# A change to a kernel

A Trainium2 kernel in raw Bass. Each change is traced through the code before it is run; then its result is given, and at the end why.

## The inputs

From the reference program:

~~~python
D_MODEL = 1024
BATCH = 1
SEQ = 512
DEPTH = 2
A_HEADS = 4
A_HEAD_DIM = 128
IDX_HEADS = 8
IDX_DIM = 64
TOPK_MAX = 256
Q_BLOCK = 128
B_HEADS = 4
B_HEAD_DIM = 128
CONV_WIDTH = 4
GDN_CHUNK = 64
C_HEADS = 4
C_KEY_DIM = 64
C_VAL_DIM = 128
RET_CHUNK = 64
D_FF = 4 * D_MODEL
ROPE_THETA = 10000.0
EPS = 1e-6
N_BRANCH = 3
A_W = A_HEADS * A_HEAD_DIM
B_W = B_HEADS * B_HEAD_DIM
C_W = C_HEADS * C_VAL_DIM
C_QK = C_HEADS * C_KEY_DIM
IN_WIDTHS = (A_W, A_HEAD_DIM, A_HEAD_DIM, IDX_HEADS * IDX_DIM, IDX_DIM, IDX_HEADS,
             B_W, B_W, B_W, B_HEADS, B_HEADS, B_W,
             C_QK, C_QK, C_W, C_W,
             N_BRANCH * D_MODEL)
IN_WIDTH = sum(IN_WIDTHS)
kernel_name = "hybrid_dsa_gdn_retention_gated_merge"
_drawn_inputs = setup_inputs
def setup_inputs(seed: int = 0) -> dict:
    key = jax.random.key(seed)
    ks = jax.random.split(key, 16)
    f32 = jnp.float32
    def gain(k, width):
        return 1.0 + 0.05 * jax.random.normal(k, (DEPTH, width), f32)
    x = jax.random.normal(ks[0], (BATCH, SEQ, D_MODEL), f32)
    ln_mix_pre = gain(ks[1], D_MODEL)
    w_in = jax.random.normal(ks[2], (DEPTH, D_MODEL, IN_WIDTH), f32) * D_MODEL ** -0.5
    gdn_conv = jax.random.normal(ks[3], (DEPTH, CONV_WIDTH, 3 * B_W), f32) * CONV_WIDTH ** -0.5
    gdn_a_log = jnp.log(jax.random.uniform(ks[4], (DEPTH, B_HEADS), f32, 1.0, 16.0))
    dt_init = jnp.exp(jax.random.uniform(ks[5], (DEPTH, B_HEADS), f32, math.log(1e-3), math.log(1e-1)))
    gdn_dt_bias = dt_init + jnp.log(-jnp.expm1(-dt_init))
    gdn_norm = gain(ks[6], B_HEAD_DIM)
    w_branch = jax.random.normal(ks[7], (DEPTH, A_W + B_W + C_W, D_MODEL), f32) * A_W ** -0.5
    w_out = jax.random.normal(ks[8], (DEPTH, D_MODEL, D_MODEL), f32) * D_MODEL ** -0.5
    ln_mix_post = gain(ks[9], D_MODEL)
    ln_mlp_pre = gain(ks[10], D_MODEL)
    w_up = jax.random.normal(ks[11], (DEPTH, D_MODEL, D_FF), f32) * D_MODEL ** -0.5
    w_down = jax.random.normal(ks[12], (DEPTH, D_FF, D_MODEL), f32) * D_FF ** -0.5
    ln_mlp_post = gain(ks[13], D_MODEL)
    return {"x": x, "ln_mix_pre": ln_mix_pre, "w_in": w_in, "gdn_conv": gdn_conv,
            "gdn_a_log": gdn_a_log, "gdn_dt_bias": gdn_dt_bias, "gdn_norm": gdn_norm,
            "w_branch": w_branch, "w_out": w_out, "ln_mix_post": ln_mix_post,
            "ln_mlp_pre": ln_mlp_pre, "w_up": w_up, "w_down": w_down, "ln_mlp_post": ln_mlp_post}
def setup_inputs(seed=0):
    import zlib
    import numpy as np
    out = dict(_drawn_inputs(seed))
    spreads = {}
    factors = {}
    for name, (base, spread) in spreads.items():
        noise = np.random.default_rng([zlib.crc32(name.encode()), seed]).standard_normal(out[name].shape)
        drawn = base * np.exp(spread * noise) if base else spread * noise
        out[name] = __import__('jax').numpy.asarray(drawn.astype(out[name].dtype))
    for name, factor in factors.items():
        out[name] = (out[name] * factor).astype(out[name].dtype)
    return out
~~~

## The kernel

This version passes the check below. Parts that the changes do not touch are left out, as marked.

~~~python
from contextlib import ExitStack
import numpy as np
import concourse.bass as bass
from concourse import mybir
F32 = mybir.dt.float32
F32R = mybir.dt.float32r
ALU = mybir.AluOpType
ACT = mybir.ActivationFunctionType
AX = mybir.AxisListType
P = 128
D = 1024
S = 512
DEPTH = 2
KT = D // P
ST = S // P
H = 4
# ... lines 17 to 19 left out
FF = 4 * D
EPS = 1e-6
# ... lines 22 to 27 left out
NMISC = IH + 2 * H
GROUPS = 2
FG = FF // P // GROUPS
TOPS = 4
PER_GROUP = 2 * FG
ROTS = 14
# ... lines 34 to 41 stand in the diff
NTAB = _at
PAR = {}
_at = 0
for _name, _w in (("gmix", KT), ("gmlp", KT), ("conv", CONVS * CW), ("gnorm", 1), ("alog", H), ("dtb", H)):
# ... lines 46 to 69 left out
    for name, half in (("swapA", 64), ("swapH", 32)):
# ... lines 71 to 82 left out
def schedule():
# ... lines 84 to 101 left out
    slab = 2.6
# ... lines 103 to 125 left out
            attention += [("soft", t), ("attend", t)]
    attention += [("split", "C", h) for h in range(H)]
# ... lines 128 to 134 stand in the diff
    dense += merges("A", 4)
    after = {("ret", 0): [("cv", 3)], ("fin_sq", "C", 0): [("cg", 3)], ("index", 1): [("turn", 8), ("ret", H - 1)],
# ... lines 137 to 142 left out
    last = [("fin_sq", "B", h) for h in range(H)] + [("fin", "B", h) for h in range(H)]
    after["fin_sq", "B", 0] = [("z", H - 1)]
    dense = [s for d in dense for s in ([d] if d[0] == "split" else [("half", *d), d])]
# ... lines 146 to 159 left out
        at = ready(i)
# ... lines 161 to 210 left out
    for half in range(2):
# ... lines 212 to 216 left out
SLAB_OF, HOLDS = slab_plan()
NSLAB = len(HOLDS)
SL_MLP = SLAB_OF["group0", 0]
def bank_plan():
    uses, last, turn, done = {}, [None] * 4, 0, 0
    def use(name, bank=None):
        nonlocal turn, done
        if bank is None:
            bank = turn % 3
            turn += 1
        if name[0] not in ("ro", "ao"):
            done += 1
        uses[name] = (bank, done, last[bank])
        last[bank] = name
    for s in ORDER:
# ... lines 232 to 266 left out
        elif k == "soft":
            for i in range(H):
                use(("as", s[1], i))
        elif k == "attend":
# ... lines 271 to 280 stand in the diff
    def use(name, signals):
        uses[name] = len(drain)
        drain.extend(signals)
    for s in ORDER:
# ... lines 285 to 302 left out
        elif k == "merge":
            n = 8 * "AB".index(s[1]) + 2 * s[2]
            use(s, [("gy", KT + n + 1), ("gy", KT + n + 2)])
# ... lines 306 to 313 stand in the diff
    with ExitStack() as ctx:
        def sb(name, shape, dt=F32, where=ctx):
            return where.enter_context(nc.sbuf_tensor(name, shape, dt))
        sems = {}
        def sem(name):
# ... lines 319 to 325 stand in the diff
        a_lo = sb("a_lo", [P, KT, S], F32R)
        raw = sb("raw", [P, 2, SLAB])
        w_hi = sb("w_hi", [P, 2, SLAB], F32R)
        w_lo = sb("w_lo", [P, 2, SLAB], F32R)
        wide = sb("wide", [P, ST, D])
        wt = wide[:].rearrange("p t (a s) -> p (t a) s", a=2)
        gt = sb("gt", [P, 4, S])
        small = sb("small", [P, 512])
# ... lines 334 to 361 left out
            f_hi = sb("f_hi", [P, FG, S], F32R, where=mlp)
            f_lo = sb("f_lo", [P, FG, S], F32R, where=mlp)
            post2 = sb("post2", [P, D], where=mlp)
        psD = [ctx.enter_context(nc.psum_tensor(f"psD{i}", [P, S], F32)) for i in range(4)]
        psM = [ctx.enter_context(nc.psum_tensor(f"psM{i}", [P, S], F32)) for i in range(4)]
        def T(name, i=0, w=None):
            a, n = TAB[name]
            w = w or n
            return tabs[:, a + i * w:a + (i + 1) * w]
# ... lines 371 to 377 stand in the diff
        gg, beta, gc = small[:, 160:176], small[:, 176:192], small[:, 192:208]
        ea, bhalf, b1 = small[:, 208:212], small[:, 212:228], small[:, 228:244]
        glast, gdif, egl, egc, kps = (small[:, 244 + 4 * i:248 + 4 * i] for i in range(5))
        mx8 = small[:, 264:272]
# ... lines 382 to 387 stand in the diff
            B[n] = xw[:, i, :]
# ... lines 389 to 394 left out
        def cut(n):
            return slice(n * P, (n + 1) * P)
# ... lines 397 to 410 left out
        def drained(name):
# ... lines 412 to 469 left out
        def mid(eng, name):
            if name[0] == "ro":
                eng.wait_ge(sem("ret_pv"), ST * name[1] + ST)
            elif name[0] == "ao":
# ... lines 474 to 479 stand in the diff
        def dbank(step, i=0):
# ... lines 481 to 491 stand in the diff
                def _(sp):
                    def load(i, s):
                        sp.dma_start(raw[:, s, :], ws[bass.ds(layer * NSLAB + i, 1)].rearrange("a p n -> (a p) n")) \
                            .then_inc(sem(f"raw_in{s}"), 16)
                    for s in range(2):
                        load(s, s)
                    with sp.Fori(1, NSLAB // 2) as it:
# ... lines 499 to 504 stand in the diff
                        pool.wait_ge(sem(f"raw_in{s}"), turn * 16 + 16)
                        pool.tensor_tensor(w_hi[:, s, 0:1], raw[:, s, 0:1], T("ones")[:, 0:1], ALU.mult)
                        pool.tensor_scalar(w_hi[:, s, 1:], raw[:, s, 1:], 1.0, 1.0, ALU.mult, ALU.mult) \
                            .then_inc(sem("w_hi"), 1)
# ... lines 509 to 520 stand in the diff
                        pe.matmul(out, lhi, rhi, start=start, stop=False)
                        pe.matmul(out, lhi, rlo, start=False, stop=False)
                        return pe.matmul(out, llo, rhi, start=False, stop=stop)
                    def tslab(out, s, ka_=KT, off=0, step=P, y=False, n=P, ks=None):
                        ins = None
                        hi, lo = (y_hi, y_lo) if y else (a_hi, a_lo)
                        for k in ks or range(ka_):
                            c = slice(k * step + off, k * step + off + n)
                            ins = passes(out, w_hi[:, s, c], w_lo[:, s, c], hi[:, k, :], lo[:, k, :],
                                         k == 0, k == ka_ - 1)
                        return ins
                    def nslab(outs, s, k0, ks, n, first, last, hi=a_hi, lo=a_lo, ts=range(ST)):
                        ins = None
                        for t in ts:
                            for k in range(ks):
                                c = slice(k * (SLAB // ks), k * (SLAB // ks) + n)
                                ins = passes(outs[t], hi[:, k0 + k, cut(t)], lo[:, k0 + k, cut(t)],
                                             w_hi[:, s, c], w_lo[:, s, c],
                                             first and k == 0, last and k == ks - 1)
                        return ins
                    def slab_in(step, i=0):
                        pe.wait_ge(sem("split"), SLAB_OF[step, i] + 1)
                        return SLAB_OF[step, i] % 2
                    def bank(u):
                        if u >= 4:
                            pe.wait_ge(sem(DRAIN[u - 4][0]), DRAIN[u - 4][1])
                        return psD[u % 4]
                    def done(ins):
                        ins.then_inc(sem("slab_done"), 1)
                    def small_bank(name):
                        b, _, before = MID[name]
                        if before is not None:
                            for s, v in drained(before):
                                pe.wait_ge(sem(s), v)
                        return psM[b]
                    def small_done(ins):
                        ins.then_inc(sem("small_done"), 1)
                    def by_heads(name, lhs, rhs):
                        ps = small_bank(name)
                        for h in range(H):
                            ins = pe.matmul(ps[:, cut(h)], lhs(h), rhs(h), start=True, stop=True)
                        small_done(ins)
                    def turn_heads(name, src):
                        ps = small_bank(name)
# ... lines 565 to 579 stand in the diff
                        if step in halved:
                            done(tslab(psD[DENSE[step] % 4][:, :], SLAB_OF[step, 0] % 2, ks=range(KT // 2, KT)))
                        else:
                            done(tslab(bank(DENSE[step])[:, :], slab_in(step)))
                    def half(*step):
# ... lines 585 to 596 left out
                    def misc_turn():
                        pe.wait_ge(sem("misc_T"), 1)
                        ps = small_bank(("misc_turn",))
                        for t in range(ST):
                            ins = pe.transpose(ps[:, t * NMISC:(t + 1) * NMISC], B["AT"][0:NMISC, cut(t)],
# ... lines 602 to 607 stand in the diff
                    def va_():
# ... lines 609 to 614 left out
                    def turn(r):
                        pe.wait_ge(sem("rot_copy"), r + 1)
                        ps = small_bank(("turn", r))
# ... lines 618 to 623 stand in the diff
                    def cv_tiles(i, ts):
                        u = DENSE["cv", 0]
                        outs = {t: (bank(u + t) if i == 0 else psD[(u + t) % 4])[:, :] for t in ts}
# ... lines 627 to 708 left out
                    def index(tb):
                        pe.wait_ge(sem("rot_done"), 9)
                        for i in range(IH):
                            hp = slice(64 * (i % 2), 64 * (i % 2) + 64)
                            ps = small_bank(("il", tb, i))
                            small_done(pe.matmul(ps[:, 0:(tb + 1) * P], iq[hp, i // 2, cut(tb)],
                                                 ik[hp, 0:(tb + 1) * P], start=True, stop=True))
# ... lines 716 to 757 left out
                    for kind, *args in ORDER:
                        if kind in steps:
# ... lines 760 to 788 stand in the diff
                                else:
                                    pe.wait_ge(sem("relu2"), g * FG + (FG - 3 + t))
                            for i in range(FG // 2):
# ... lines 792 to 826 stand in the diff
                        act.wait_ge(sem("conv"), j + 1)
# ... lines 828 to 874 left out
                    def decay(n):
                        ps = mid(act, ("gb", n))
                        if n:
# ... lines 878 to 885 stand in the diff
                        act.wait_ge(sem("glast"), n + 1)
                        sig(act.activation(egc, gc[:, n * H:(n + 1) * H], ACT.Exp), "esm")
# ... lines 888 to 902 left out
                    def index(tb):
                        for i in range(IH):
                            ps = mid(act, ("il", tb, i))
                            q = IH * (tb - 1) + i
                            if q >= 2:
                                act.wait_ge(sem("score"), 9 * (tb - 1) + i - 1 if i >= 2 else 9 * (tb - 1))
                            sig(act.activation(rl[:, i % 2, 0:(tb + 1) * P], ps[:, 0:(tb + 1) * P], ACT.Relu,
                                               scale=0.125), "relu")
# ... lines 911 to 965 left out
                    def mgate(br, n):
# ... lines 967 to 970 left out
                        if n >= 4:
                            act.wait_ge(sem("gy"), KT + n - 3)
# ... lines 973 to 979 left out
                    for kind, *args in ORDER:
                        if kind in steps:
                            steps[kind](*args)
# ... lines 983 to 989 stand in the diff
                    slab(act, ("merge", "B", 3))
                    act.preload_act_table_set("natural_log_exp_and_others")
# ... lines 992 to 1008 stand in the diff
                        .then_inc(sem("gain2_in"), 16)
                    with act.Fori(0, GROUPS) as g:
                        act.wait_ge(sem("slab_done"), g * PER_GROUP + SL_MLP)
                        with act.Fori(0, FG // 4) as it:
                            for i in range(4):
                                act.wait_ge(sem("relu2"), g * FG + it * 4 + (i + 1))
                                act.copy(f_hi[:, bass.ds(it * 4 + i, 1), :].rearrange("p a s -> p (a s)"),
# ... lines 1016 to 1048 stand in the diff
                        cw = par_("conv")[:, CW * j:CW * j + CW]
                        sig(dve.tensor_scalar(dst, ps[:, :], cw[:, CW - 1:CW], None, ALU.mult), "tap")
                        for d in range(1, CW):
                            own("tap")
                            ins = dve.scalar_tensor_tensor(out=dst[:, d:], in0=ps[:, 0:S - d],
# ... lines 1054 to 1083 left out
                    def gcum():
                        ps = mid(dve, ("gcum",))
# ... lines 1086 to 1091 stand in the diff
                        ps = mid(dve, ("turn", r))
                        sig(dve.tensor_tensor(m2, ps[:, :], T("sin" + kind), ALU.mult), "rot_sin")
# ... lines 1094 to 1105 left out
                            sig(dve.tensor_tensor(rp[:, i % 2, 0:w], ps[:, 0:w], T("decay", h, S)[:, 0:w],
                                                  ALU.mult), "ret_p")
# ... lines 1108 to 1196 left out
                        sig(dve.tensor_tensor(sc[:, cut(tb)], sc[:, cut(tb)], T("maskadd"), ALU.add), "score")
# ... lines 1198 to 1207 left out
                            sig(dve.tensor_tensor(negb[:, w], work[:, w], sc[:, w], ALU.is_equal), "kept")
# ... lines 1209 to 1245 left out
                    def swish(kind, h):
                        dst = (gt if kind == "cg" else oc)[:, h, :]
                        dve.wait_ge(sem(kind + "_t"), h + 1)
# ... lines 1249 to 1279 left out
                    for kind, *args in ORDER:
                        if kind in steps:
                            steps[kind](*args)
                        elif kind in ("cg", "z"):
                            swish(kind, *args)
                    for k in range(KT):
# ... lines 1286 to 1345 stand in the diff
    matrices = {"in": w_in, "branch": a["w_branch"][i], "out": a["w_out"][i], "up": a["w_up"][i],
                "down": a["w_down"][i],
# ... lines 1348 to 1350 left out
    for to, (name, k0, ks, c0, n) in zip(slabs, HOLDS):
# ... lines 1352 to 1368 left out
    post = np.stack([np.concatenate([np.broadcast_to(a["ln_mix_post"][i], (P, D)),
                                     np.broadcast_to(a["ln_mlp_post"][i], (P, D))], 1) for i in range(DEPTH)])
# ... lines 1371 to 1378 left out
~~~

## The check

Each version is built for the chip and then run in the instruction-level simulator with its race detector on. The run must end, and the outputs must be finite and agree with the reference within bounds. A version can fail by a data race, a semaphore race, a deadlock, NaN or inf, wrong values, a read of memory that it has not written, or a refusal by the build. The simulator fills memory that was never written with NaN and refuses most reads of bytes that still belong to an earlier tile.

## Change 1, to the kernel above

~~~diff
--- before.py
+++ after.py
@@ -34,8 +34,8 @@
 CONVS = 3 * H
 TAB = {}
 _at = 0
-for _name, _w in (("cosA", S), ("sinA", S), ("cosI", S), ("sinI", S), ("cosR", S), ("sinR", S), ("decay", H * S),
-                  ("ident", P), ("ones", P), ("tri", P), ("swapA", P), ("swapH", P), ("maskadd", P),
+for _name, _w in (("ident", P), ("ones", P), ("cosA", S), ("sinA", S), ("cosI", S), ("sinI", S), ("cosR", S), ("sinR", S), ("decay", H * S),
+                  ("tri", P), ("swapA", P), ("swapH", P), ("maskadd", P),
                   ("level", 7 * P)):
     TAB[_name] = (_at, _w)
     _at += _w
@@ -128,7 +128,7 @@
     dense = [("cv", i) for i in range(4)] + [("rot", r) for r in range(5, ROTS)] + [("cg", h) for h in range(H)]
     dense += [("gate", "C", n) for n in range(KT)]
     dense += [("mgate", "A", n) for n in range(4)] + [("mergeC", j) for j in range(4)]
-    dense += [("z", h) for h in range(H)] + [("split", "A", h) for h in range(H)]
+    dense += [("split", "A", h) for h in range(H)] + [("z", h) for h in range(H)]
     def merges(b, early):
         return [s for j in range(4) for s in [("mgate", b, n) for n in (2 * j, 2 * j + 1) if n >= early] +
                 [("merge", b, j)]]
@@ -271,10 +271,11 @@
             use(("ao", s[1]), 3)
             for m in range(s[1] + 1):
                 use(("pt", s[1], m))
+    before_out = list(last)
     for i in range(KT):
-        use(("h2T", i), i % 4)
-    return uses, last
-MID, MID_LAST = bank_plan()
+        use(("h2T", i), 3)
+    return uses, before_out
+MID, BEFORE_OUT = bank_plan()
 FIN = {(_b, _h): 4 * _i + _h + 1 for _i, _b in enumerate("CB") for _h in range(H)}
 def dense_plan():
     uses, drain = {}, []
@@ -306,8 +307,7 @@
         elif k == "mgate":
             use(s, [("gtanh", 8 * "AB".index(s[1]) + s[2] + 1)])
     assert len(drain) % 4 == 0
-    for half in range(2):
-        use(f"out{half}", [("mix_out", ST * half + t + 1) for t in range(ST)])
+    use("out1", [("gained", ST + t + 1) for t in range(ST)])
     return uses, drain
 DENSE, DRAIN = dense_plan()
 def build(nc, ws, par, post, tab, x_in, out):
@@ -319,7 +319,7 @@
             if name not in sems:
                 sems[name] = ctx.enter_context(nc.semaphore(name))
             return sems[name]
-        x_state = nc.dram_tensor("x_state", (P, ST * D), F32, kind="Internal").ap()
+        kept = {n: ctx.enter_context(nc.semaphore(n)) for n in ("basics_in", "tables_in", "x_saved")}
         tabs = sb("tabs", [P, NTAB])
         pars = sb("pars", [P, NPAR])
         a_hi = sb("a_hi", [P, KT, S], F32R)
@@ -371,7 +371,6 @@
         def par_(name):
             a, n = PAR[name]
             return pars[:, a:a + n]
-        ssq, lnv, rstd = small[:, 0:4], small[:, 4:8], small[:, 8:12]
         iw = small[:, 16:48]
         ab, nab, bb_ = small[:, 48:64], small[:, 64:80], small[:, 80:96]
         e1, l1, eb, sp = small[:, 96:112], small[:, 112:128], small[:, 128:144], small[:, 144:160]
@@ -382,6 +381,59 @@
         rmax, nmax, rsum, rinv = (small[:, 272 + 4 * i:276 + 4 * i] for i in range(4))
         bneg = small[:, 288:289]
         ghalf = small[:, 289:290]
+        def norm_cols(norm, t):
+            at = 296 + 28 * ("post_mix", "pre_mlp", "post_mlp", "pre_mix").index(norm) + 7 * t
+            return [small[:, at + i:at + i + 1] for i in range(7)]
+        def act_norm(act, sig, own, run=""):
+            def squares(norm, t, part, src):
+                if "any_sq" in sig.seen:
+                    own(sig.seen["any_sq"])
+                n = src.shape[-1] // S
+                sq = gt[:, 0:n, :].rearrange("p a s -> p (a s)")
+                sig(act.activation(sq, src, ACT.Square, accum_out=norm_cols(norm, t)[part]), "sq_" + norm + run)
+                sig.seen["any_sq"] = "sq_" + norm + run
+            def root(norm, t, parts):
+                cols = norm_cols(norm, t)
+                if parts == 2:
+                    act.wait_ge(sem("sum_" + norm + run), t + 1)
+                else:
+                    own("sq_" + norm + run)
+                v = cols[2 if parts == 2 else 0]
+                sig(act.activation(cols[5], v, ACT.Ln, scale=1.0 / D, bias=EPS), "ln_" + norm + run)
+                own("ln_" + norm + run)
+                sig(act.activation(cols[4], cols[5], ACT.Exp, scale=-0.5), "r_" + norm + run)
+            return squares, root
+        def dve_norm(dve, sig, own, run=""):
+            def total(norm, t):
+                cols = norm_cols(norm, t)
+                dve.wait_ge(sem("sq_" + norm + run), ST + t + 1)
+                sig(dve.tensor_tensor(cols[2], cols[0], cols[1], ALU.add), "sum_" + norm + run)
+            def rstd(norm, t, parts):
+                cols = norm_cols(norm, t)
+                dve.wait_ge(sem("r_" + norm + run), t + 1)
+                v = cols[2 if parts == 2 else 0]
+                sig(dve.tensor_scalar(cols[3], v, -0.5 / D, -0.5 * EPS, ALU.mult, ALU.add), "n1" + run)
+                own("n1" + run)
+                sig(dve.scalar_tensor_tensor(out=cols[5], in0=cols[4], scalar=cols[3], in1=cols[4],
+                                             op0=ALU.mult, op1=ALU.mult), "n2" + run)
+                own("n2" + run)
+                sig(dve.scalar_tensor_tensor(out=cols[6], in0=cols[5], scalar=1.5, in1=cols[4],
+                                             op0=ALU.add, op1=ALU.mult), "rstd" + run)
+                own("rstd" + run)
+                return cols[6]
+            def diagonal(norm, t):
+                r = rstd(norm, t, 1)
+                sig(dve.tensor_scalar(wide[:, t, 0:P], T("ident"), r, None, ALU.mult), "diag_" + norm + run)
+            return total, rstd, diagonal
+        def signals(eng):
+            seen = {}
+            def sig(ins, name):
+                seen[name] = seen.get(name, 0) + 1
+                ins.then_inc(sem(name), 1)
+            def own(name):
+                eng.wait_ge(sem(name), seen[name])
+            sig.seen = seen
+            return seen, sig, own
         names = ["gtri", "bI", "E", "MT", "AT", "Kp", "Kpp", "vb", "qs", "X"]
         B = {n: bw[:, i, :] for i, n in enumerate(names)}
         for i, n in enumerate(["XT", "CT", "P1", "wTn", "vn", "eg", "St", "tmp"]):
@@ -474,6 +526,8 @@
                 eng.wait_ge(sem("att_pv"), (name[1] + 1) * (name[1] + 2) // 2)
             else:
                 eng.wait_ge(sem("small_done"), MID[name][1])
+            if name[0] == "h2T":
+                return (psM + psD)[name[1]]
             return psM[MID[name][0]]
         def slab(eng, step, i=0):
             eng.wait_ge(sem("slab_done"), SLAB_OF[step, i] + 1)
@@ -481,11 +535,31 @@
             return psD[(DENSE[step] + i) % 4]
         with nc.Block() as block:
             @block.sync
-            def _(sp_):
-                sp_.dma_start(tabs[:], tab).then_inc(sem("tables_in"), 16)
-                sp_.dma_start(x[:], x_in.rearrange("p (t d) -> p t d", t=ST)).then_inc(sem("x_in"), 16)
-                sp_.wait_ge(sem("tables_in"), 16)
-                sp_.wait_ge(sem("x_in"), 16)
+            def _(sp):
+                basics = 2 * P
+                sp.dma_start(tabs[:, 0:basics], tab[:, 0:basics]).then_inc(kept["basics_in"], 16)
+                for t in range(ST):
+                    sp.dma_start(x[:, t, :], x_in[:, t * D:(t + 1) * D]).then_inc(sem(f"x_in{t}"), 16)
+                sp.dma_start(tabs[:, basics:], tab[:, basics:]).then_inc(kept["tables_in"], 16)
+                for t in range(ST):
+                    sp.dma_start(out[:, t * D:(t + 1) * D], x_in[:, t * D:(t + 1) * D]) \
+                        .then_inc(kept["x_saved"], 16)
+            @block.scalar
+            def _(act):
+                seen, sig, own = signals(act)
+                squares, root = act_norm(act, sig, own, "_first")
+                act.preload_act_table_set("natural_log_exp_and_others")
+                for t in range(ST):
+                    act.wait_ge(sem(f"x_in{t}"), 16)
+                    squares("pre_mix", t, 0, x[:, t, :])
+                    root("pre_mix", t, 1)
+            @block.vector
+            def _(dve):
+                seen, sig, own = signals(dve)
+                total, rstd, diagonal = dve_norm(dve, sig, own, "_first")
+                dve.wait_ge(kept["basics_in"], 16)
+                for t in range(ST):
+                    diagonal("pre_mix", t)
         with nc.Fori(0, DEPTH) as layer:
             with nc.Block() as block:
                 @block.sync
@@ -499,6 +573,9 @@
                         for s in range(2):
                             sp.wait_ge(sem("split"), it * 2 + (s - 1))
                             load(it * 2 + s, s)
+                    for t in range(ST):
+                        sp.wait_ge(sem("x2"), t + 1)
+                        sp.dma_start(out[:, t * D:(t + 1) * D], x[:, t, :]).then_inc(kept["x_saved"], 16)
                 @block.gpsimd
                 def _(pool):
                     def split(i, s, turn):
@@ -509,12 +586,20 @@
                         pool.wait_ge(sem("w_hi"), i + 1)
                         pool.tensor_tensor(w_lo[:, s, :], raw[:, s, :], w_hi[:, s, :].bitcast(F32), ALU.subtract) \
                             .then_inc(sem("split"), 1)
+                    pool.wait_ge(kept["basics_in"], 16)
                     for s in range(2):
                         split(s, s, 0)
                     with pool.Fori(1, NSLAB // 2) as it:
                         for s in range(2):
                             pool.wait_ge(sem("slab_done"), it * 2 + (s - 1))
                             split(it * 2 + s, s, it)
+                    pool.wait_ge(sem("gain2_in"), 16)
+                    for half in range(2):
+                        for t in range(ST):
+                            pool.wait_ge(sem("sq_post_mlp"), ST * half + t + 1)
+                            w = wide[:, t, half * S:(half + 1) * S]
+                            pool.tensor_tensor(w, w, post2[:, half * S:(half + 1) * S], ALU.mult) \
+                                .then_inc(sem("gained2"), 1)
                 @block.tensor
                 def _(pe):
                     def passes(out, lhi, llo, rhi, rlo, start, stop):
@@ -565,15 +650,14 @@
                         for h in range(H):
                             ins = pe.transpose(ps[:, cut(h)], src(h), T("ident"))
                         small_done(ins)
-                    def activation_T(which):
+                    def scaled_T(ps, t, k):
+                        return pe.matmul(ps[:, cut(t)], x[:, t, cut(k)], wide[:, t, 0:P], start=True, stop=True)
+                    def norm():
                         for k in range(KT):
-                            ps = small_bank((which, k))
+                            ps = small_bank(("hT", k))
                             for t in range(ST):
-                                ins = pe.transpose(ps[:, cut(t)], wide[:, t, cut(k)], T("ident"))
+                                ins = scaled_T(ps, t, k)
                             small_done(ins)
-                    def norm():
-                        pe.wait_ge(sem("scaled"), ST)
-                        activation_T("hT")
                         pe.wait_ge(sem("a_lo"), KT)
                     halved = set()
                     def dense_T(step):
@@ -602,6 +686,7 @@
                                                T("ident")[0:NMISC, 0:NMISC])
                         small_done(ins)
                     def gcum():
+                        pe.wait_ge(kept["tables_in"], 16)
                         pe.wait_ge(sem("g"), 1)
                         ps = small_bank(("gcum",))
                         small_done(pe.matmul(ps[:, 0:ST * H], T("tri"), gg, start=True, stop=True))
@@ -618,6 +703,8 @@
                         small_done(pe.matmul(ps[:, :], T("swapA" if r >= 9 else "swapH"), wt[:, r % 2, :],
                                              start=True, stop=True))
                     def unit(j):
+                        if j == 0:
+                            pe.wait_ge(kept["tables_in"], 16)
                         pe.wait_ge(sem("unit_sq"), j + 1)
                         ps = small_bank(("unit", j))
                         small_done(pe.matmul(ps[:, :], T("ones"), wt[:, 6 + j % 2, :], start=True, stop=True))
@@ -760,29 +847,53 @@
                             steps[kind](*args)
                         elif kind in ("cg", "z", "gate", "mgate"):
                             dense_T((kind, *args))
-                    for half in range(2):
-                        u = DENSE[f"out{half}"]
-                        outs = [bank(u + t)[:, :] for t in range(ST)]
-                        for i in range(4):
-                            if half == 0:
-                                pe.wait_ge(sem("a_lo"), KT + 2 * i + 2)
-                            s = slab_in(f"out{half}", i)
-                            done(nslab(outs, s, 2 * i, 2, S, i == 0, i == 3))
-                    pe.wait_ge(sem("scaled"), 2 * ST)
-                    activation_T("h2T")
-                    pe.wait_ge(sem("a_lo"), 3 * KT)
+                    for i in range(4):
+                        if i == 0:
+                            for b in range(4):
+                                for name, v in drained(BEFORE_OUT[b]):
+                                    pe.wait_ge(sem(name), v)
+                        pe.wait_ge(sem("a_lo"), KT + 2 * i + 2)
+                        done(nslab([psM[t][:, :] for t in range(ST)], slab_in("out0", i), 2 * i, 2, S, i == 0, i == 3))
+                    outs = [bank(DENSE["out1"] + t)[:, :] for t in range(ST)]
+                    assert DENSE["out1"] % 4 == 0
+                    for i in range(3):
+                        done(nslab(outs, slab_in("out1", i), 2 * i, 2, S, i == 0, False))
+                    s = slab_in("out1", 3)
+                    for t in range(ST):
+                        ins = nslab(outs, s, 6, 2, S, False, True, ts=[t])
+                        if t < ST - 1:
+                            ins.then_inc(sem("out_tile"), 1)
+                    done(ins)
+                    pe.wait_ge(sem("gained"), ST)
+                    for t in range(ST - 1):
+                        pe.wait_ge(sem("diag_pre_mlp"), t + 1)
+                        for k in range(4):
+                            scaled_T(psM[k], t, k)
+                    pe.wait_ge(sem("gained"), 2 * ST)
+                    for t in range(ST - 1):
+                        for k in range(4, KT):
+                            scaled_T(psD[k - 4], t, k)
+                    pe.wait_ge(sem("diag_pre_mlp"), ST)
+                    for k in range(KT):
+                        small_done(scaled_T((psM + psD)[k], ST - 1, k))
                     with pe.Fori(0, GROUPS) as g:
                         for i in range(4):
                             pe.wait_ge(sem("split"), g * PER_GROUP + (SL_MLP + i + 1))
                             pe.wait_ge(sem(f"hid_free{i}"), g + 1)
-                            done(tslab(psD[i][:, :], i % 2))
+                            if i == 0:
+                                for k in range(KT):
+                                    pe.wait_ge(sem("a_lo"), 2 * KT + k + 1)
+                                    ins = tslab(psM[0][:, :], 0, ks=[k])
+                                done(ins)
+                            else:
+                                done(tslab(psM[i][:, :], i % 2))
                         with pe.Fori(1, FG // 4) as it:
                             for i in range(4):
                                 pe.wait_ge(sem("split"), g * PER_GROUP + it * 4 + (SL_MLP + i + 1))
                                 pe.wait_ge(sem("relu2"), g * FG + it * 4 + (i - 3))
-                                done(tslab(psD[i][:, :], i % 2))
+                                done(tslab(psM[i][:, :], i % 2))
                         for half in range(2):
-                            outs = [(psM if half == 0 else psD)[t][:, :] for t in range(ST)]
+                            outs = [(psD if half == 0 else psM)[t][:, :] for t in range(ST)]
                             for t in range(ST):
                                 if half == 0:
                                     pe.wait_ge(sem(f"acc_free{t}"), g + 1)
@@ -792,35 +903,23 @@
                                 if half == 0:
                                     pe.wait_ge(sem("f_lo"), g * FG + (2 * i + 2))
                                 pe.wait_ge(sem("split"), g * PER_GROUP + (SL_MLP + FG + 8 * half + i + 1))
-                                done(nslab(outs, i % 2, 2 * i, 2, S, i == 0, i == FG // 2 - 1, hi=f_hi, lo=f_lo))
+                                for t in range(ST):
+                                    ins = nslab(outs, i % 2, 2 * i, 2, S, i == 0, i == FG // 2 - 1, hi=f_hi, lo=f_lo,
+                                                ts=[t])
+                                    if half == 1 and i == FG // 2 - 1 and t < ST - 1:
+                                        ins.then_inc(sem("down_tile"), 1)
+                                done(ins)
                 @block.scalar
                 def _(act):
-                    seen = {}
-                    def sig(ins, name):
-                        seen[name] = seen.get(name, 0) + 1
-                        ins.then_inc(sem(name), 1)
-                    def own(name):
-                        act.wait_ge(sem(name), seen[name])
-                    def rms_rows(src, wait):
-                        for t in range(ST):
-                            wait(t)
-                            if seen.get("sq", 0) >= 1:
-                                own("sq")
-                            sig(act.activation(gt[:, 2 * (t % 2):2 * (t % 2) + 2, :].rearrange("p a s -> p (a s)"),
-                                               src[:, t, :], ACT.Square, accum_out=ssq[:, t:t + 1]), "sq")
-                        own("sq")
-                        sig(act.activation(lnv, ssq, ACT.Ln, scale=1.0 / D, bias=EPS), "rln")
-                        own("rln")
-                        sig(act.activation(rstd, lnv, ACT.Exp, scale=-0.5), "rstd")
+                    seen, sig, own = signals(act)
+                    squares, root = act_norm(act, sig, own)
                     def hi_T(which, gen, gain):
                         for k in range(KT):
                             ps = mid(act, (which, k))
                             sig(act.activation(a_hi[:, k, :], ps[:, :], ACT.Copy, scale=gain[:, k:k + 1]), "a_hi")
                     act.dma_start(pars[:], par[bass.ds(layer, 1)].rearrange("a p n -> (a p) n")) \
                         .then_inc(sem("pars_in"), 16)
-                    act.dma_start(x_state, x[:].rearrange("p t d -> p (t d)")).then_inc(sem("x_saved"), 16)
                     def norm():
-                        rms_rows(x, lambda t: None)
                         act.wait_ge(sem("pars_in"), 16)
                         hi_T("hT", 0, par_("gmix"))
                     def silu(j):
@@ -878,8 +977,8 @@
                             act.wait_ge(sem("St"), n)
                             act.wait_ge(sem("qs"), n)
                         else:
-                            act.wait_ge(sem("x_saved"), 16)
-                            act.wait_ge(sem("scaled"), ST)
+                            act.wait_ge(kept["x_saved"], layer * (16 * ST) + 16 * ST)
+                            mid(act, ("hT", KT - 1))
                         sig(act.activation(B["eg"], ps[:, :], ACT.Exp), "eg")
                         act.wait_ge(sem("emin"), n + 1)
                         sig(act.activation(B["E"], B["E"], ACT.Exp), "E")
@@ -983,7 +1082,7 @@
                         elif kind in ("cg", "z"):
                             swish(kind, *args)
                         if kind == "split" and args == ["B", H - 1]:
-                            act.dma_start(x[:].rearrange("p t d -> p (t d)"), x_state).then_inc(sem("x_back"), 16)
+                            act.dma_start(x[:].rearrange("p t d -> p (t d)"), out).then_inc(sem("x_back"), 16)
                             act.dma_start(pg[:, 0:2, :].rearrange("p a s -> p (a s)"),
                                           post[bass.ds(layer, 1)].rearrange("a p n -> (a p) n")[:, 0:D]) \
                                 .then_inc(sem("gain_in"), 16)
@@ -992,17 +1091,22 @@
                     for k in range(KT):
                         act.wait_ge(sem("merged"), KT + k + 1)
                         sig(act.mul(a_hi[:, k, :], wt[:, k, :], 0.5), "a_hi")
-                    for half in range(2):
-                        slab(act, f"out{half}", 3)
-                        if half == 0:
-                            act.wait_ge(sem("a_lo"), 2 * KT)
-                        for t in range(ST):
-                            sig(act.copy(wide[:, t, half * S:(half + 1) * S],
-                                         psD[(DENSE[f"out{half}"] + t) % 4][:, :]), "mix_out")
-                    own("mix_out")
-                    rms_rows(wide, lambda t: None)
-                    act.wait_ge(sem("mix_out"), 8)
-                    rms_rows(x, lambda t: act.wait_ge(sem("x1"), t + 1))
+                    slab(act, "out0", 3)
+                    for t in range(ST):
+                        squares("post_mix", t, 0, psM[t][:, :])
+                    act.wait_ge(sem("a_lo"), 2 * KT)
+                    for t in range(ST + 1):
+                        if t < ST:
+                            if t < ST - 1:
+                                act.wait_ge(sem("out_tile"), t + 1)
+                            else:
+                                slab(act, "out1", 3)
+                            squares("post_mix", t, 1, psD[t][:, :])
+                            root("post_mix", t, 2)
+                        if t:
+                            act.wait_ge(sem("x1"), t)
+                            squares("pre_mlp", t - 1, 0, x[:, t - 1, :])
+                            root("pre_mlp", t - 1, 1)
                     hi_T("h2T", 2, par_("gmlp"))
                     act.wait_ge(sem("x1"), ST)
                     act.dma_start(post2[:], post[bass.ds(layer, 1)].rearrange("a p n -> (a p) n")[:, D:2 * D]) \
@@ -1016,33 +1120,32 @@
                                          gt[:, i, :]).then_inc(sem("f_hi"), 1)
                     for t in range(ST):
                         act.wait_ge(sem(f"acc_free{t}"), GROUPS + 1)
-                        act.wait_ge(sem(f"hid_free{t}"), GROUPS + 1)
-                    rms_rows(wide, lambda t: None)
+                        squares("post_mlp", t, 0, wide[:, t, 0:S])
+                    for t in range(ST + 1):
+                        if t < ST:
+                            act.wait_ge(sem(f"hid_free{t}"), GROUPS + 1)
+                            squares("post_mlp", t, 1, wide[:, t, S:D])
+                            root("post_mlp", t, 2)
+                        if t:
+                            act.wait_ge(sem("x2"), t)
+                            squares("pre_mix", t - 1, 0, x[:, t - 1, :])
+                            root("pre_mix", t - 1, 1)
                 @block.vector
                 def _(dve):
-                    seen = {}
-                    def sig(ins, name):
-                        seen[name] = seen.get(name, 0) + 1
-                        ins.then_inc(sem(name), 1)
-                    def own(name):
-                        dve.wait_ge(sem(name), seen[name])
+                    seen, sig, own = signals(dve)
+                    total, rstd, diagonal = dve_norm(dve, sig, own)
                     def f32(ap):
                         return ap.bitcast(F32)
-                    def norm_rows(gen):
-                        dve.wait_ge(sem("rstd"), gen)
-                        for t in range(ST):
-                            sig(dve.tensor_scalar(wide[:, t, :], x[:, t, :], rstd[:, t:t + 1], None, ALU.mult), "scaled")
-                    def lo_T(which, gen, gain):
-                        for k in range(KT):
-                            dve.wait_ge(sem("a_hi"), gen * KT + k + 1)
-                            ps = psM[MID[which, k][0]]
-                            sig(dve.scalar_tensor_tensor(out=a_lo[:, k, :], in0=ps[:, :], scalar=gain[:, k:k + 1],
-                                                         in1=f32(a_hi[:, k, :]), op0=ALU.mult, op1=ALU.subtract), "a_lo")
+                    def lo_tile(which, gen, k, gain):
+                        dve.wait_ge(sem("a_hi"), gen * KT + k + 1)
+                        ps = mid(dve, (which, k))
+                        sig(dve.scalar_tensor_tensor(out=a_lo[:, k, :], in0=ps[:, :], scalar=gain[:, k:k + 1],
+                                                     in1=f32(a_hi[:, k, :]), op0=ALU.mult, op1=ALU.subtract), "a_lo")
                     def norm():
-                        norm_rows(1)
                         dve.wait_ge(sem("pars_in"), 16)
                         sig(dve.tensor_scalar(ghalf, par_("gnorm"), 0.5, None, ALU.mult), "ghalf")
-                        lo_T("hT", 0, par_("gmix"))
+                        for k in range(KT):
+                            lo_tile("hT", 0, k, par_("gmix"))
                     def conv(j):
                         slab(dve, ("conv", j))
                         ps, dst = dbank(("conv", j)), qkv[:, j, :]
@@ -1086,6 +1189,8 @@
                         sig(dve.tensor_copy(gc, ps[:, 0:ST * H]), "gc")
                     def turn(r):
                         dst, kind = rot_dest(r)
+                        if r == 0:
+                            dve.wait_ge(kept["tables_in"], 16)
                         dve.wait_ge(sem("rot_copy"), r + 1)
                         m1, m2 = wt[:, 2 + r % 2, :], wt[:, 4 + r % 2, :]
                         sig(dve.tensor_tensor(m1, wt[:, r % 2, :], T("cos" + kind), ALU.mult), "rot_cos")
@@ -1286,60 +1391,90 @@
                         dve.wait_ge(sem("a_hi"), KT + k + 1)
                         sig(dve.scalar_tensor_tensor(out=a_lo[:, k, :], in0=wt[:, k, :], scalar=0.5,
                                                      in1=f32(a_hi[:, k, :]), op0=ALU.mult, op1=ALU.subtract), "a_lo")
-                    def residual(gen, gain):
-                        dve.wait_ge(sem("rstd"), gen)
-                        for t in range(ST):
-                            sig(dve.scalar_tensor_tensor(out=wide[:, t, :], in0=wide[:, t, :], scalar=rstd[:, t:t + 1],
-                                                         in1=gain, op0=ALU.mult, op1=ALU.mult), "post")
-                            own("post")
-                            sig(dve.tensor_tensor(x[:, t, :], x[:, t, :], wide[:, t, :], ALU.add), "x1")
+                    gain = pg[:, 0:2, :].rearrange("p a s -> p (a s)")
                     dve.wait_ge(sem("x_back"), 16)
                     dve.wait_ge(sem("gain_in"), 16)
-                    residual(2, pg[:, 0:2, :].rearrange("p a s -> p (a s)"))
-                    own("x1")
-                    norm_rows(3)
-                    lo_T("h2T", 2, par_("gmlp"))
+                    def gained(t, half):
+                        dve.wait_ge(sem("sq_post_mix"), ST * half + t + 1)
+                        w = slice(half * S, (half + 1) * S)
+                        sig(dve.tensor_tensor(wide[:, t, w], (psM, psD)[half][t][:, :], gain[:, w], ALU.mult), "gained")
+                    for t in range(ST):
+                        gained(t, 0)
+                    for t in range(ST + 1):
+                        if t < ST:
+                            total("post_mix", t)
+                            gained(t, 1)
+                            r = rstd("post_mix", t, 2)
+                            own("gained")
+                            sig(dve.scalar_tensor_tensor(out=x[:, t, :], in0=wide[:, t, :], scalar=r, in1=x[:, t, :],
+                                                         op0=ALU.mult, op1=ALU.add), "x1")
+                        if t:
+                            own("x1")
+                            diagonal("pre_mlp", t - 1)
+                    for k in range(KT):
+                        lo_tile("h2T", 2, k, par_("gmlp"))
+                        if k < 4:
+                            own("a_lo")
+                            dve.sem_inc(sem(f"hid_free{k}"), 1)
+                    own("a_lo")
+                    for t in range(ST):
+                        dve.sem_inc(sem(f"acc_free{t}"), 1)
                     mid(dve, ("h2T", KT - 1))
                     sig(dve.memset(wide[:], 0.0), "zeroed")
-                    dve.wait_ge(sem("mix_out"), 8)
-                    for t in range(ST):
-                        dve.sem_inc(sem(f"hid_free{t}"), 1)
-                        dve.sem_inc(sem(f"acc_free{t}"), 1)
                     own("zeroed")
-                    with dve.Fori(0, GROUPS) as g:
+                    def hidden(g):
                         with dve.Fori(0, FG // 4) as it:
                             for i in range(4):
-                                dve.wait_ge(sem("slab_done"), g * PER_GROUP + it * 4 + (SL_MLP + i + 1))
-                                dve.tensor_scalar(gt[:, i, :], psD[i][:, :], 0.0, None, ALU.max) \
+                                dve.wait_ge(sem("slab_done"), it * 4 + g * PER_GROUP + (SL_MLP + i + 1))
+                                dve.tensor_scalar(gt[:, i, :], psM[i][:, :], 0.0, None, ALU.max) \
                                     .then_inc(sem("relu1"), 1)
-                                dve.wait_ge(sem("relu1"), g * FG + it * 4 + (i + 1))
-                                dve.tensor_tensor(gt[:, i, :], gt[:, i, :], psD[i][:, :], ALU.mult) \
+                                dve.wait_ge(sem("relu1"), it * 4 + g * FG + (i + 1))
+                                dve.tensor_tensor(gt[:, i, :], gt[:, i, :], psM[i][:, :], ALU.mult) \
                                     .then_inc(sem("relu2"), 1)
-                                dve.wait_ge(sem("f_hi"), g * FG + it * 4 + (i + 1))
+                                dve.wait_ge(sem("f_hi"), it * 4 + g * FG + (i + 1))
                                 dve.tensor_tensor(f_lo[:, bass.ds(it * 4 + i, 1), :].rearrange("p a s -> p (a s)"),
                                                   gt[:, i, :],
                                                   f32(f_hi[:, bass.ds(it * 4 + i, 1), :].rearrange("p a s -> p (a s)")),
                                                   ALU.subtract).then_inc(sem("f_lo"), 1)
-                        for half in range(2):
-                            dve.wait_ge(sem("slab_done"), g * PER_GROUP + (SL_MLP + FG + 8 * half + 8))
-                            for t in range(ST):
-                                w = wide[:, t, half * S:(half + 1) * S]
-                                ps = (psM if half == 0 else psD)[t]
-                                dve.tensor_tensor(w, w, ps[:, :], ALU.add) \
-                                    .then_inc(sem(f"acc_free{t}" if half == 0 else f"hid_free{t}"), 1)
+                    def add_half0(g):
+                        dve.wait_ge(sem("slab_done"), g * PER_GROUP + (SL_MLP + FG + 8))
+                        for t in range(ST):
+                            w = wide[:, t, 0:S]
+                            dve.tensor_tensor(w, w, psD[t][:, :], ALU.add).then_inc(sem(f"acc_free{t}"), 1)
+                    def add_half1(g, t):
+                        if t < ST - 1:
+                            dve.wait_ge(sem("down_tile"), g * (ST - 1) + (t + 1))
+                        else:
+                            dve.wait_ge(sem("slab_done"), g * PER_GROUP + (SL_MLP + PER_GROUP))
+                        w = wide[:, t, S:D]
+                        dve.tensor_tensor(w, w, psM[t][:, :], ALU.add).then_inc(sem(f"hid_free{t}"), 1)
+                    with dve.Fori(0, GROUPS - 1) as g:
+                        hidden(g)
+                        add_half0(g)
+                        for t in range(ST):
+                            add_half1(g, t)
                         for t in range(ST):
                             dve.wait_ge(sem(f"acc_free{t}"), g + 2)
                             dve.wait_ge(sem(f"hid_free{t}"), g + 2)
-                    dve.wait_ge(sem("gain2_in"), 16)
-                    residual(4, post2[:])
-                    own("x1")
+                    hidden(GROUPS - 1)
+                    add_half0(GROUPS - 1)
+                    for t in range(ST + 1):
+                        if t < ST:
+                            add_half1(GROUPS - 1, t)
+                            total("post_mlp", t)
+                            r = rstd("post_mlp", t, 2)
+                            dve.wait_ge(sem("gained2"), ST + t + 1)
+                            sig(dve.scalar_tensor_tensor(out=x[:, t, :], in0=wide[:, t, :], scalar=r, in1=x[:, t, :],
+                                                         op0=ALU.mult, op1=ALU.add), "x2")
+                        if t:
+                            own("x2")
+                            diagonal("pre_mix", t - 1)
             ids = [s.num for s in sems.values()]
             nc.all_engine_barrier(sems_to_clear=range(min(ids), max(ids) + 1))
         with nc.Block() as block:
             @block.sync
-            def _(sp_):
-                sp_.dma_start(out.rearrange("p (t d) -> p t d", t=ST), x[:]).then_inc(sem("x_out"), 16)
-                sp_.wait_ge(sem("x_out"), 16)
+            def _(sp):
+                sp.wait_ge(kept["x_saved"], 16 * ST * (DEPTH + 1))
 def lay_out(i, a):
     f = np.float32
     w_in = a["w_in"][i]
~~~

### Trace

1. Hunks in order.
- TAB: ident and ones move to columns 0..255.
- dense order: split A now precedes z.
- bank_plan: h2T entries all go to bank 3; `BEFORE_OUT` is the snapshot of last users.
- dense_plan: only out1 remains, drained by `gained`.
- kept semaphores replace `x_state`; out becomes the save area.
- norm helpers: columns small 296..407.
- mid: h2T k maps to `(psM + psD)[k]`.
- First block: split DMAs, norm on ACT and DVE.
- Sync: four x to out DMAs. Pool: basics wait, `gained2`.
- PE: diagonal matmuls, tables waits, out0 in psM, out1 in psD, MLP banks swapped, `out_tile`, `down_tile`.
- ACT and DVE: per-tile norms, x1/x2, unrolled last group.
- Final block waits on x_saved.

2. Kept counts. Before the loop four DMAs give x_saved 64. `layer * (16 * ST) + 16 * ST` is 64 at layer 0 and 128 at layer 1, after four more saves. The final wait is 16*4*3 = 192. Each value needs every DMA issued so far, so no partial count meets it. The kept semaphores are made before any `sem(...)`, so they are outside the ids from min to max if numbers are handed out in order. The clear is `range(min(ids), max(ids) + 1)`.

3. Is x overwritten while a save DMA reads it? xw aliases x. ACT waits for x_saved and for `mid(act, ("hT", KT - 1))` before writing `B["eg"]`; the latter covers PE's new reads of x. DVE passes all eight `lo_tile("hT", ...)`, each with its small_done wait. Out is rewritten only after x2, which follows x_back on DVE, so the DRAM reload is finished too. Closed.

4. Norm columns. at = 296 + 84 + 21, plus 6, gives 407 of 512. Root with one part waits for its own square, then Ln, then Exp. DVE waits `r_` before reusing cols[5]. Arithmetic: cols[3] = -0.5(m+eps), cols[5] = cols[3]·r², cols[6] = (1.5+cols[5])·r, one Newton step, with own waits between. The Trainium skill warns that a scalar operand written by the preceding Vector op is stale without a wait; `own("n1" + run)`, `own("n2" + run)` and `own("rstd" + run)` supply them.

5. Diagonal matmul. lhsT is x[tokens, 128 features], rhs is diag(r); the output is feature by token, scaled by r: the same as transposing the scaled row. Four column slices of a bank each use start=True. The Trainium skill's PSUM page says a start clears bits over the bank, not data; nothing accumulates, so earlier slices stay.

6. Diagonals crossing a block end: the first DVE block's last `diag_pre_mix_first` has no consumer wait, and PE reads wide in the next block. Likewise `diag_pre_mix` at the end of a layer, just before the clear. Does the boundary order them? The old code let DVE's final x write be followed by ACT's read in the next layer across the same boundary, but it had `own("x1")` first. The new last diagonal has no such own. The order rests on the block exit and `all_engine_barrier` waiting for completion, whose bodies are not printed. A barrier that also clears semaphores would have to drain engines to be usable; this remains the open risk.

7. out0 and out1. At i=0 PE waits for drained users of all four psM banks. Its last a_lo wait is 8+6+2 = 16. ACT squares psM[t] after slab out0,3; DVE `gained` waits sq_post_mix t+1, so ACT and DVE never read one bank together. Half 1 counts run 5..8, matching `ST * half + t + 1`. out_tile gives 1, 2, 3 and tile 3 uses slab_done. The assert keeps out1 on psD[t].
The gained product overwrites wide, which was wt. Its last readers made a_hi and a_lo, both finished before slab out0,3. gt is free by the same chain.

8. Interlock of the two five-trip loops. t=0: ACT square, then root waits sum 1; DVE total gives it, then x1=1. t=1: ACT does square and root for tile 1, then waits x1≥1; DVE does x1 tile 1, then diagonal(0) waits r_pre_mlp≥1, which ACT reaches without needing that diagonal. t=4: ACT waits x1≥4, DVE diagonal(3) waits r 4. No cycle. The diagonal overwrites wide after own("x1").

9. h2T. PE waits gained 4 before psM and 8 before psD; all eight banks get tiles 0..2, then tile 3 with small_done per k. The plan adds one per h2T name, so counts agree. DVE waits a_hi 16+k+1 before the same bank. hid_free k rises after a_lo k for k<4; acc_free after all eight. The wide memset follows small_done of h2T 7.

10. MLP. Group 0 i=0: PE waits a_lo 17..24 and accumulates psM[0], start at k=0, stop at k=7. The hidden middle trip, it=2, waits relu2 at 8+i-3. Down half 0 needs acc_free g+1 (1, then 2); half 1 needs relu2 13..16 plus g*16. down_tile per group is 3: waits 1..3, then 4..6. The last slab_done is g*32+SL_MLP+32. Group 1 psM needs hid_free 2, from group 0's adds. The unrolled last group passes a plain integer g, and `it*4 + ...` leads with the loop value.

11. Tail. ACT waits acc_free 3 (1+2). Pool multiplies half 0 after sq 1..4 and half 1 after 5..8; DVE's x2 waits gained2 4+t+1. Pool waits gain2_in, and works on SBUF only. Sync saves tile t after x2; the later diagonal touches wide, not x. No wait returns to an earlier engine in a circle.

12. Tables. Pool waits basics; the first DVE block waits basics. PE gcum and unit(0) wait tables; DVE turn(0) waits. PE's turn uses swapH or swapA with no own table wait. Is gcum or unit(0) earlier in ORDER? The schedule lines are left out. The wait in unit, which itself reads only ones, suits an early step covering later ones. DVE consumers of gcum inherit the order.

13. z after split A: z reads a_hi/a_lo; split bodies and their waits are left out. ORDER, SLAB_OF and DENSE are all rebuilt from the same list; drain totals are unchanged except out0, and both asserts guard alignment.

14. Weighing: no printed line yields a fault. The riskiest new access is PE's read of the diagonal across the block boundary, then PE's first swap read. ACT/DVE reads of one PSUM bank close on `dve.wait_ge(sem("sq_post_mix"), ST * half + t + 1)`. The forecast is a pass, with a data race as the likeliest alternative.

Verdict before the run: it passes the check (chance of passing: 73 in 100).

### Result

The version passed the check.

## Why change 1 passed

A near version failed with a data race:

~~~text
RaceCondition: Single-core race (core 0)
READ(small) without proper synchronization with prior op WRITE(small) which is DVE instruction #606, but this READ is only synchronized with DVE instructions through #604.
Prior Instruction I-6517 : DVE TensorScalarPtr wait:S[r_post_mix]>=1 out=[dt.float32@small_set+299:[[512, 128], [1, 1]]] in=[dt.float32@small_set+298:[[512, 128], [1, 1]], -0.00048828125, -0.0000005] op0=AluOpType.mult reverse0=False op1=AluOpType.add reverse1=False apply_transpose=False is_tensor_scalar_addr=False is_scalar_tensor_tensor=False is_tensor_tensor_scan=False negate_second_output=False  update:S[n1]++1
[cut]
~~~

From that version to this one:

~~~diff
--- before.py
+++ after.py
@@ -413,12 +413,12 @@
                 dve.wait_ge(sem("r_" + norm + run), t + 1)
                 v = cols[2 if parts == 2 else 0]
-                sig(dve.tensor_scalar(cols[3], v, -0.5 / D, -0.5 * EPS, ALU.mult, ALU.add), "n1")
-                own("n1")
+                sig(dve.tensor_scalar(cols[3], v, -0.5 / D, -0.5 * EPS, ALU.mult, ALU.add), "n1" + run)
+                own("n1" + run)
                 sig(dve.scalar_tensor_tensor(out=cols[5], in0=cols[4], scalar=cols[3], in1=cols[4],
-                                             op0=ALU.mult, op1=ALU.mult), "n2")
-                own("n2")
+                                             op0=ALU.mult, op1=ALU.mult), "n2" + run)
+                own("n2" + run)
                 sig(dve.scalar_tensor_tensor(out=cols[6], in0=cols[5], scalar=1.5, in1=cols[4],
-                                             op0=ALU.add, op1=ALU.mult), "rstd")
-                own("rstd")
+                                             op0=ALU.add, op1=ALU.mult), "rstd" + run)
+                own("rstd" + run)
                 return cols[6]
             def diagonal(norm, t):
~~~

The fragile place is the reuse of one norm helper in two blocks. The block before the loop runs `diagonal("pre_mix", t)` four times, and `signals` then starts a fresh `seen` for the layer block. No clear is printed between them: `sems_to_clear` comes at the end of a layer.

In the near version both blocks used `"n1"`, so layer 0 found that semaphore already at 4. Its first `own("n1")` waited for 1 and passed at once. The message names the unprotected write: the `tensor_scalar` that waits `r_post_mix` for 1, writes `small` column 299 and increments `n1`. The likely reader is the next `scalar_tensor_tensor`, which takes `cols[3]` as its scalar; the part of the message shown prints no reader instruction. Synchronization reached only #604, and the write was #606.

This version passes `run="_first"` before the loop, so `"n1" + run`, `"n2" + run` and `"rstd" + run` are separate semaphores. In the layer they start at 0, and each wait again means its own instruction. The code supplies the stale count. The rule that a same-engine read of a fresh `[P,1]` scalar needs a wait comes from the Trainium skill's VectorE page, and the message agrees with it.

The trace in hindsight. The forecast was right. Step 4 decided it by quoting `own("n1" + run)` and the same-engine scalar rule. It checked that the waits exist, never that their semaphores start at 0 in layer 0, so the suffix went unexplained. Step 3's alias of x, step 12's order of the table readers and step 13's split bodies rested on left-out lines. Step 2 assumed how semaphore numbers are handed out, and step 6 assumed what the barrier does. The pass settles the doubts of steps 6 and 12 for the checker only; no run on a chip is shown.

To carry over. When a helper that waits on counts from a fresh `seen` is called in two blocks with no semaphore clear between them, check that every semaphore it uses, the self-waits included, has a different name in each block or starts from zero.
